# A change to a kernel

A Trainium2 kernel in raw Bass. Each change is traced through the code before it is run; then its result is given, and at the end why.

## The inputs

From the reference program:

~~~python
D_MODEL = 1024
BATCH = 1
SEQ = 512
DEPTH = 1
CHUNK = 64
Q_BLOCK = 128
D_FF = 2816
EPS = 1e-6
GLA_HEADS = 4
GLA_DK = 48
GLA_DV = 96
GLA_RANK = 16
GLA_GATE_NORM = 16.0
DIFF_HEADS = 4
DIFF_DQK = 48
DIFF_DV = 96
CONV_DIM = 256
CONV_WIDTH = 3
NUM_BUCKETS = 32
MAX_DISTANCE = 128
GLA_WIDTH = GLA_HEADS * GLA_DV
DIFF_WIDTH = DIFF_HEADS * DIFF_DV
MIX_WIDTH = GLA_WIDTH + DIFF_WIDTH + CONV_DIM
IN_SPLITS = (GLA_HEADS * GLA_DK, GLA_HEADS * GLA_DK, GLA_WIDTH, GLA_RANK, GLA_WIDTH,
             DIFF_HEADS * 2 * DIFF_DQK, DIFF_HEADS * 2 * DIFF_DQK, DIFF_WIDTH,
             CONV_DIM, CONV_DIM, CONV_DIM)
N_IN = 3088
kernel_name = "hybrid_gla_diffattn_shortconv_macaron"
_drawn_inputs = setup_inputs
def setup_inputs(seed: int = 0) -> dict:
    key = jax.random.key(seed)
    ks = jax.random.split(key, 32)
    f32 = jnp.float32
    def nrm(i, shape, scale):
        return jax.random.normal(ks[i], shape, f32) * scale
    def gain(i, shape):
        return 1.0 + 0.02 * jax.random.normal(ks[i], shape, f32)
    L = DEPTH
    return {
        "x": nrm(0, (BATCH, SEQ, D_MODEL), 1.0),
        "ffn1_norm": gain(1, (L, D_MODEL)),
        "ffn1_gate": nrm(2, (L, D_MODEL, D_FF), D_MODEL ** -0.5),
        "ffn1_up": nrm(3, (L, D_MODEL, D_FF), D_MODEL ** -0.5),
        "ffn1_down": nrm(4, (L, D_FF, D_MODEL), D_FF ** -0.5),
        "mix_norm": gain(5, (L, D_MODEL)),
        "w_in": nrm(6, (L, D_MODEL, N_IN), D_MODEL ** -0.5),
        "gla_gk_up": nrm(7, (L, GLA_RANK, GLA_HEADS * GLA_DK), GLA_RANK ** -0.5),
        "gla_gk_bias": nrm(8, (L, GLA_HEADS * GLA_DK), 0.1),
        "gla_norm": gain(9, (L, GLA_DV)),
        "diff_lambda_q1": nrm(10, (L, DIFF_DQK), 0.1),
        "diff_lambda_k1": nrm(11, (L, DIFF_DQK), 0.1),
        "diff_lambda_q2": nrm(12, (L, DIFF_DQK), 0.1),
        "diff_lambda_k2": nrm(13, (L, DIFF_DQK), 0.1),
        "diff_subln": gain(14, (L, DIFF_DV)),
        "rel_bias": nrm(15, (NUM_BUCKETS, DIFF_HEADS), 0.5),
        "conv_w": nrm(16, (L, CONV_WIDTH, CONV_DIM), CONV_WIDTH ** -0.5),
        "w_out": nrm(17, (L, MIX_WIDTH, D_MODEL), MIX_WIDTH ** -0.5),
        "ffn2_norm": gain(18, (L, D_MODEL)),
        "ffn2_gate": nrm(19, (L, D_MODEL, D_FF), D_MODEL ** -0.5),
        "ffn2_up": nrm(20, (L, D_MODEL, D_FF), D_MODEL ** -0.5),
        "ffn2_down": nrm(21, (L, D_FF, D_MODEL), D_FF ** -0.5),
        "final_norm": gain(22, (D_MODEL,)),
    }
def setup_inputs(seed=0):
    import zlib
    import numpy as np
    out = dict(_drawn_inputs(seed))
    spreads = {}
    factors = {'ffn1_norm': 4.591,
     'gla_gk_bias': 4.232,
     'gla_norm': 8.0,
     'diff_subln': 7.666,
     'ffn2_norm': 8.0,
     'final_norm': 2.822}
    for name, (base, spread) in spreads.items():
        noise = np.random.default_rng([zlib.crc32(name.encode()), seed]).standard_normal(out[name].shape)
        drawn = base * np.exp(spread * noise) if base else spread * noise
        out[name] = __import__('jax').numpy.asarray(drawn.astype(out[name].dtype))
    for name, factor in factors.items():
        out[name] = (out[name] * factor).astype(out[name].dtype)
    return out
~~~

## The kernel

This version passes the check below. Parts that the changes do not touch are left out, as marked.

~~~python
import math
from contextlib import ExitStack
import numpy as np
import concourse.bass as bass
from concourse import mybir
F32 = mybir.dt.float32
F32R = mybir.dt.float32r
U32 = mybir.dt.uint32
ACT = mybir.ActivationFunctionType
ALU = mybir.AluOpType
AX_X = mybir.AxisListType.X
P = 128
D = 1024
S = 512
FF = 2816
KT = D // P
FT = FF // P
NB = S // P
EPS = 1e-6
LAM_INIT = 0.8 - 0.6 * math.exp(0.0)
DK, DV, RANK = 48, 96, 16
HEADS = 4
CHUNK = 64
NCHUNK = S // CHUNK
GW = HEADS * DV
# ... lines 26 to 32 left out
T_DQK, T_GQ, T_GK, T_CONV = 0, 8, 10, 12
N_T = 18
MIX = ([("N", NAT_DV, k, n) for k, n in NAT_PARTS] + [("T", t) for t in range(T_CONV)]
# ... lines 36 to 40 left out
MX = DN1 + 2 * KT
# ... lines 42 to 45 left out
def hook(j, half):
    return 2 * j + half
# ... lines 48 to 56 stand in the diff
H_GTR = hook(25, 1)
LEVELS = [32, 16, 8, 4, 2, 1]
# ... lines 59 to 64 stand in the diff
    if s < MX or s >= DN2:
        return DNW
    kind = MIX[s - MX]
    return UPW if kind[0] == "T" else kind[3] * GW
def build_layer(nc, xT, up_w, down_w, t_w, nat_w, out_w, gains, gk_up, gk_bias, gla_gain, diff_gain,
                lam_qk, rel_bias, conv_w, onehot, decay_mats, level_masks, ident_c, out):
    tvec = nc.dram_tensor("bias_by_distance", (HEADS, P, 5 * P), F32, kind="Internal")
    with ExitStack() as ctx:
        def sb(name, shape, dt=F32, stack=ctx):
            return stack.enter_context(nc.sbuf_tensor(name, shape, dt))
        def sem(name):
            return ctx.enter_context(nc.semaphore(name))
        x = sb("x", [P, KT, S])
        xg_hi = sb("xg_hi", [P, KT, S], F32R)
        xg_lo = sb("xg_lo", [P, KT, S], F32R)
# ... lines 80 to 82 left out
        rinv = sb("rinv", [P, S])
        sq_sum = sb("sq_sum", [P, S])
        sq = sb("sq", [P, S])
        ones = sb("ones", [P, P])
        ident = sb("ident", [P, P])
# ... lines 88 to 94 stand in the diff
        gla_g = sb("gla_g", [P, DV])
        diff_g = sb("diff_g", [P, DV])
        with ExitStack() as st:
            onehot_s = sb("onehot_s", [32, 5 * P], stack=st)
            relb = sb("relb", [32, HEADS], stack=st)
            lamin = sb("lamin", [DK, 4], stack=st)
            lamprod = sb("lamprod", [DK, 2], stack=st)
        with ExitStack() as st:
            h_hi = sb("h_hi", [P, FT, S], F32R, stack=st)
            h_lo = sb("h_lo", [P, FT, S], F32R, stack=st)
            gate_s = sb("gate_s", [P, 2, S], stack=st)
            up_s = sb("up_s", [P, 2, S], stack=st)
        mixed_hi = sb("mixed_hi", [P, KT, S], F32R)
        mixed_lo = sb("mixed_lo", [P, KT, S], F32R)
        odiff = sb("odiff", [P, NB, GW])
        gqk = sb("gqk", [P, 4, S])
# ... lines 111 to 114 left out
        small = sb("small", [P, 160])
        bias_row = sb("bias_row", [P, 2 * P])
        gkup = sb("gkup", [P, 2 * P])
        with ExitStack() as st:
            dbias = sb("dbias", [P, HEADS, S], stack=st)
            dqk = sb("dqk", [P, 2, 2, S], stack=st)
            u = sb("u", [P, 3, 2, S], stack=st)
            pT = sb("pT", [P, 2, S], stack=st)
            dv = sb("dv", [P, NB, GW], stack=st)
        tv_s = dv[0:HEADS].rearrange("h b f -> h (b f)")[:, 0:5 * P]
        e_dec = sb("e_dec", [P, 8, S])
        a_comp = sb("a_comp", [P, 2, 2, NB, CHUNK])
        kd = sb("kd", [P, 2, NB, P])
        masks = sb("masks", [P, 7, CHUNK])
        lz = sb("lz", [P, 2, S])
# ... lines 130 to 135 left out
        ps = ctx.enter_context(nc.psum_tensor("ps", [P, 8, S], F32))
        ps8 = ps[:, 4:6, :].rearrange("p a (m t) -> p (a m) t", t=P)
        STAT = 7
        x_loaded = [sem(f"x_loaded{k}") for k in range(KT)]
        start_loaded = sem("start_loaded")
        mix_loaded, masks_loaded = sem("mix_loaded"), sem("masks_loaded")
        bias_stored = sem("bias_stored")
        bias_loaded = sem("bias_loaded")
        raw_loaded = [sem("raw_loaded0"), sem("raw_loaded1")]
        out_stored = sem("out_stored")
# ... lines 146 to 151 stand in the diff
        silu_done, h_ready = sem("silu_done"), sem("h_ready")
        h_hi_ready, h_lo_ready = sem("h_hi_ready"), sem("h_lo_ready")
        start_mm, start_act, start_dve, bias_mm = (sem(n) for n in ("start_mm", "start_act", "start_dve", "bias_mm"))
        tile_copied, nat_copied = sem("tile_copied"), sem("nat_copied")
        scores_ready, scores_read = sem("scores_ready"), sem("scores_read")
        max_ready, exp_ready = sem("max_ready"), sem("exp_ready")
        probs_ready, probsT_ready, probsT_copied = sem("probs_ready"), sem("probsT_ready"), sem("probsT_copied")
        pv_done, pv_copied = sem("pv_done"), sem("pv_copied")
        z_ready, z_act, z_added, logsig_ready = sem("z_ready"), sem("z_act"), sem("z_added"), sem("logsig_ready")
        expo_ready, decay_ready, products_ready = sem("expo_ready"), sem("decay_ready"), sem("products_ready")
# ... lines 162 to 165 left out
        onorm_rms, onorm_ready, final_ready = sem("onorm_rms"), sem("onorm_ready"), sem("final_ready")
# ... lines 167 to 176 left out
        def _(sp):
            def load(s, src, n=0):
                if not (isinstance(n, int) and s + n < 2):
                    sp.wait_ge(lo_ready, n + (s - 1))
                sp.dma_start(raw[:, slot(s), 0:slab_width(s)], src).then_inc(raw_loaded[slot(s)], 16)
            def load_ffn(f, up0, dn0):
                first = 1 if up0 == 0 else 0
                with sp.Fori(first, FT) as m:
                    for half in range(2):
                        load(up0 + half, up_w[f, m, half], 2 * m)
# ... lines 187 to 199 stand in the diff
            load_ffn(0, UP1, DN1)
            for j, kind in enumerate(MIX):
                if kind[0] == "T":
                    load(MX + j, t_w[kind[1]])
                else:
                    load(MX + j, nat_w[kind[1], :, kind[2] * GW:(kind[2] + kind[3]) * GW])
                if j == 1:
                    sp.wait_ge(bias_stored, 16)
            with sp.Fori(0, KT // 2) as i:
                for half in range(2):
# ... lines 210 to 226 stand in the diff
                rows = bass.AP(tvec, h * P * 5 * P + P - 1, [[5 * P - 1, P], [1, S]])
                pool.dma_start(dbias[:, h, :], rows).then_inc(bias_loaded, 16)
            for dst, src in ((dmat, decay_mats), (bias_row[:], gk_bias), (gkup[:], gk_up)):
# ... lines 230 to 235 stand in the diff
                pe.wait_ge(lo_ready, n + (s + 1))
            def three(out_ap, a, b, first, last):
                pe.matmul(out_ap, a[0], b[0], start=first, stop=False)
                pe.matmul(out_ap, a[0], b[1], start=False, stop=False)
# ... lines 240 to 254 stand in the diff
                for k in range(KT):
                    if first_use is not None:
                        pe.wait_ge(xg_lo_ready, first_use + k + 1)
# ... lines 258 to 260 left out
            def ffn_up(f, up0):
                phase = 2 * f
                def pair(i, b):
                    m = 2 * i + b
                    first = isinstance(i, int) and m == 0
                    n = 4 * i
                    if not (isinstance(i, int) and f == 0):
                        pe.wait_ge(gate_scaled, FT * f + m - 1)
                        pe.wait_ge(up_scaled, FT * f + m - 1)
                    g = up0 + 2 * b
# ... lines 271 to 281 stand in the diff
            def ffn_down(f, dn0):
                phase = 2 * f
                half = FT // 2
                def tile(m, b, n, first=False):
                    pe.wait_ge(sq_added, KT * (phase + 1) + m - 1)
# ... lines 287 to 297 left out
                    tile(b, b, 0, b == 0)
# ... lines 299 to 312 stand in the diff
                h, i = divmod(n, NB)
                w = (i + 1) * P
                if i == 0:
                    pe.wait_ge(tile_copied, T_DQK + 2 * h + 2)
# ... lines 317 to 362 left out
            def level(p, idx):
                lv = L_ORDER[idx]
                n = 7 * p + idx
                if n == 0:
                    pe.wait_ge(mix_hi_ready, 3)
                    pe.wait_ge(mix_lo_ready, 3)
                    pe.wait_ge(tile_copied, T_GK + 2)
                if idx == 0:
                    pe.wait_ge(decay_ready, NB * (p + 1))
                if n >= 2:
# ... lines 373 to 378 stand in the diff
                        for c in range(2):
                            t = slice(b * P + c * CHUNK, b * P + (c + 1) * CHUNK)
                            a = gqk[r, 2 + p, t] if lv == L_DIAG else e_dec[r, lv, t]
# ... lines 382 to 462 left out
            for j, kind in enumerate(MIX):
# ... lines 464 to 477 left out
                else:
# ... lines 479 to 483 left out
                    for b in range(NB):
                        for k in range(k0, k0 + nk):
                            if sec == NAT_DV and b == 0:
                                pe.wait_ge(xg_lo_ready, KT + k + 1)
# ... lines 488 to 491 left out
                        if b == 1:
                            side(hook(j, 0))
                    last.then_inc(slab_used, 1)
# ... lines 495 to 501 stand in the diff
                s = WO + b
                wait_slab(s, n)
                pe.wait_ge(sq_added, 2 * KT + m - 1)
# ... lines 505 to 512 left out
            with pe.Fori(1, KT // 2) as i:
                for b in range(2):
# ... lines 515 to 523 stand in the diff
                if not (isinstance(n, int) and s + n < 2):
                    act.wait_ge(slab_used, n + (s - 1))
# ... lines 526 to 562 stand in the diff
                for b in range(2):
                    pair(FT // 2 - 1, b)
            def ffn_down(f, dn0, gi):
                phase = 2 * f + 1
                def tile(i, b):
# ... lines 568 to 571 left out
                    if last:
                        split_hi(s + n + 2)
                        split_hi(s + n + 3)
                    else:
# ... lines 576 to 582 stand in the diff
                    for b in range(2):
# ... lines 584 to 600 stand in the diff
                if 0 <= n < UNITS:
# ... lines 602 to 605 left out
                    act.activation(pT[:, n % 2, 0:w], ps[:, 6, 0:w], ACT.Copy).then_inc(probsT_copied, 1)
# ... lines 607 to 611 left out
            def attention_exp(n):
                w = (n % NB + 1) * P
                act.wait_ge(max_ready, n + 1)
                for mp in range(2):
                    col = 8 * (n % 2) + mp
                    last = act.activation(u[:, n % 3, mp, 0:w], u[:, n % 3, mp, 0:w], ACT.Exp, scale=DK ** -0.5,
                                          bias=small[:, col + 2:col + 3], accum_out=small[:, col + 4:col + 5])
# ... lines 619 to 651 left out
            def side(hk):
                n = hk - H_ATT
                attention_copies(n - 2)
                if 0 <= n < UNITS:
                    attention_exp(n)
                if hk == H_Z:
                    log_sigmoid()
                if hk == H_ONORM:
                    output_rms(0, 1.0 / DV)
                if hk == H_OTR:
                    mixed_hi_copies(0, (3, 4, 5), (6, 7))
                for p in range(2):
                    if 0 <= hk - H_X[p] < NB:
                        decays(p, hk - H_X[p])
                    if hk == H_L[p] + 1:
                        act.wait_ge(kdT_ready, p + 1)
                        act.activation(kd[:, p, :, :], ps[:, 4 + 2 * p, :], ACT.Copy).then_inc(kd_copied, 1)
                if hk == H_O:
                    output_rms(1, 1.0 / (DV * DK))
                if hk == H_GTR:
                    mixed_hi_copies(3, (0, 1, 2), (4, 5))
                for c in range(2):
                    if hk == hook(23 + 3 * c, 1):
                        act.wait_ge(tile_copied, T_CONV + 3 * c + 3)
                        act.activation(mixed_hi[:, 6 + c, :], shared[:, 2, :], ACT.Copy).then_inc(mix_hi_ready, 1)
            n_nat = 0
            for j, kind in enumerate(MIX):
# ... lines 679 to 689 stand in the diff
                    dst = (dv, gv, ggate)[kind[1]]
                    for b in range(NB):
                        act.activation(dst[:, b, :], ps[:, b, 0:GW], ACT.Silu if kind[1] == NAT_GATE else ACT.Copy,
                                       scale=rnat[:, b:b + 1]).then_inc(nat_copied, 1)
                    n_nat += 1
                side(hook(j, 1))
            def out_tile(i, b):
                m = 2 * i + b
                if isinstance(i, int) and m >= KT - 2:
                    split_hi(WO + m + 2)
# ... lines 700 to 706 stand in the diff
                for b in range(2):
                    out_tile(i, b)
            for b in range(2):
# ... lines 710 to 716 stand in the diff
            def result(ins):
                ins.then_inc(dve_result, 1)
                made[0] += 1
                dve.wait_ge(dve_result, made[0])
            def split_lo(s, n=0):
                if isinstance(s, int) and s >= END:
                    return
                dve.wait_ge(hi_ready, n + (s + 1))
# ... lines 725 to 748 stand in the diff
                    n = 4 * i
# ... lines 750 to 778 stand in the diff
                for b in range(2):
                    pair(FT // 2 - 1, b)
            def update(k, bank, scale):
                dve.scalar_tensor_tensor(x[:, k, :], ps[:, bank, :], scale, x[:, k, :], ALU.mult, ALU.add)\
                    .then_inc(x_updated, 1)
            def ffn_down(f, dn0, gi):
                phase = 2 * f + 1
                def tile(i, b):
# ... lines 787 to 796 left out
                    if last:
# ... lines 798 to 804 stand in the diff
                    for b in range(2):
# ... lines 806 to 829 stand in the diff
                if t < T_GQ:
                    dst = dqk[:, (t // 2) % 2, t % 2, :]
                    if t >= 4:
                        dve.wait_ge(scores_ready, NB * (t // 2 - 1))
                elif t < T_CONV:
                    dst = gqk[:, t - T_GQ, :]
                else:
                    dst = shared[:, (t - T_CONV) % 3, :]
                    if t == T_CONV:
                        dve.wait_ge(expo_ready, 2 * NB)
                factor = shared[:, 3, :] if t in (T_CONV + 2, T_CONV + 5) else rinv[:]
                dve.wait_ge(slab_used, MX + j + 1)
                dve.tensor_tensor(dst, ps[:, t % 2, :], factor, ALU.mult).then_inc(tile_copied, 1)
# ... lines 843 to 845 left out
            def attention_max(n):
                h, i = divmod(n, NB)
                w = (i + 1) * P
                if n >= 3:
                    dve.wait_ge(probsT_ready, n - 2)
                dve.wait_ge(scores_ready, n + 1)
                col = 8 * (n % 2)
                for mp in range(2):
                    last = dve.tensor_tensor_reduce(
                        out=u[:, n % 3, mp, 0:w], in0=ps[:, 4 + mp, 0:w], in1=dbias[:, h, S - w:S], scale=1.0,
                        scalar=-3e38, op0=ALU.add, op1=ALU.max, accum_out=small[:, col + mp:col + mp + 1])
                last.then_inc(scores_read, 1)
                dve.wait_ge(scores_read, n + 1)
                dve.tensor_scalar(small[:, col + 2:col + 4], small[:, col:col + 2], -DK ** -0.5, None, ALU.mult)\
                    .then_inc(max_ready, 1)
            def attention_combine(n):
                w = (n % NB + 1) * P
                col = 8 * (n % 2)
                dve.wait_ge(exp_ready, n + 1)
                result(dve.reciprocal(small[:, col + 6:col + 8], small[:, col + 4:col + 6]))
                result(dve.tensor_tensor(small[:, col + 7:col + 8], small[:, col + 7:col + 8], lam[:, 3:4], ALU.mult))
                result(dve.tensor_scalar(u[:, n % 3, 1, 0:w], u[:, n % 3, 1, 0:w], small[:, col + 7:col + 8], None,
                                         ALU.mult))
                dve.scalar_tensor_tensor(u[:, n % 3, 0, 0:w], u[:, n % 3, 0, 0:w], small[:, col + 6:col + 7],
                                         u[:, n % 3, 1, 0:w], ALU.mult, ALU.subtract).then_inc(probs_ready, 1)
            def gates():
                dve.wait_ge(z_ready, 1)
                dve.tensor_tensor(glog[:, :, :], ps[:, 4:6, :].rearrange("p a (b f) -> p (a b) f", f=2 * P),
                                  bias_row[:, None, :].to_broadcast([P, NB, 2 * P]), ALU.add).then_inc(z_added, 1)
                dve.wait_ge(z_act, 3)
                dve.scalar_tensor_tensor(glog_flat, glog_flat, 0.0, gate_tmp,
                                         ALU.min, ALU.subtract).then_inc(logsig_ready, 1)
            def products(p):
# ... lines 879 to 890 stand in the diff
                    .then_inc(qb_ready, 1)
            def merge(p, idx):
                n = 7 * p + idx
                if n == 0:
                    dve.wait_ge(masks_loaded, 16)
# ... lines 896 to 901 stand in the diff
                mask = masks[:, L_ORDER[idx], :].bitcast(U32)[:, None, None, :].to_broadcast([P, 2, NB, CHUNK])
# ... lines 903 to 958 left out
            def convolution(c):
# ... lines 960 to 968 left out
                result(dve.tensor_tensor(y, y, rinv[:], ALU.mult))
            def conv_lo(c):
                dve.wait_ge(mix_hi_ready, (4, 8)[c])
# ... lines 972 to 980 stand in the diff
                    output_norm(0)
# ... lines 982 to 1002 left out
                for c in range(2):
                    if hk == hook(22 + 3 * c, 1):
                        convolution(c)
# ... lines 1006 to 1026 stand in the diff
                    split_lo(WO + m + 2)
                else:
# ... lines 1029 to 1035 stand in the diff
                for b in range(2):
                    out_tile(i, b)
            for b in range(2):
# ... lines 1039 to 1048 stand in the diff
    large = 8 + (np.log(np.maximum(n, 1).astype(np.float32) / np.float32(8)) / np.float32(math.log(16.0))
                 * np.float32(8)).astype(np.int32)
# ... lines 1051 to 1055 left out
    for lv, hs in enumerate(LEVELS):
# ... lines 1057 to 1065 left out
    for lv, hs in enumerate(LEVELS):
# ... lines 1067 to 1102 left out
    gains = np.stack([a[n].reshape(KT, P) for n, _ in order]).transpose(2, 0, 1)
# ... lines 1104 to 1130 left out
~~~

## The check

Each version is built for the chip and then run in the instruction-level simulator with its race detector on. The run must end, and the outputs must be finite and agree with the reference within bounds. A version can fail by a data race, a semaphore race, a deadlock, NaN or inf, wrong values, a read of memory that it has not written, or a refusal by the build. The simulator fills memory that was never written with NaN and refuses most reads of bytes that still belong to an earlier tile. The race detector takes semaphore waits and drains, with what follows from them, as order. Queue order serves between TensorE's matmuls and transposes, except in the row-tile case below; on another engine it does not order a compute instruction's write after an earlier compute instruction's read, whatever the distance. It also counts as data races, when nothing orders them, two engines on one PSUM bank and 32-partition quadrant, reads included; two matmuls from different row tiles of one tiling mode into one bank and quadrant; and two Pool instructions in which different Q7 cores both read or both write the same 16 partitions, the cores being counted from each operand's start partition. A wait on an engine's compute instruction covers its earlier compute instructions. Most reads of SBUF or PSUM bytes last written under another tensor's name are refused, padding included.

## Change 1, to the kernel above

~~~diff
--- before.py
+++ after.py
@@ -48,9 +48,9 @@
 H_ATT = hook(5, 0)
 UNITS = HEADS * NB
 H_Z = hook(13, 0)
-H_X = [hook(14, 1), hook(18, 1)]
-H_L = [hook(17, 0), hook(21, 0)]
-H_ONORM = hook(14, 1)
+H_X = [hook(14, 1), hook(18, 0)]
+H_L = [hook(17, 0), hook(20, 1)]
+H_ONORM = hook(15, 0)
 H_OTR = hook(16, 0)
 H_U = hook(22, 0)
 H_O = hook(24, 0)
@@ -59,6 +59,7 @@
 L_DIAG, L_CUM, L_SUF = 6, 6, 7
 L_ORDER = [L_DIAG] + list(range(6))
 L_SPLIT = 3
+FINAL_ON_DVE = [True, True, False, True, True, False, True, True]
 def slab_width(s):
     if s < DN1 or WO <= s < DN2:
         return UPW
@@ -88,7 +89,7 @@
         gain = sb("gain", [P, 4, KT])
         eps_t = sb("eps_t", [P, 1])
         one_t = sb("one_t", [P, 1])
-        zero_t = sb("zero_t", [P, 1])
+        root_scrap = sb("root_scrap", [P, 1])
         rnat = sb("rnat", [P, NB])
         lam = sb("lam", [P, 4])
         convw = sb("convw", [P, 2, 3])
@@ -146,6 +147,9 @@
         consts_set = sem("consts_set")
         hi_ready, lo_ready, slab_used = sem("hi_ready"), sem("lo_ready"), sem("slab_used")
         x_updated, squared, sq_added = sem("x_updated"), sem("squared"), sem("sq_added")
+        diag_ready, products_q_ready = sem("diag_ready"), sem("products_q_ready")
+        final_squared, xgain_ready = sem("final_squared"), sem("xgain_ready")
+        gain_loaded, pool_final = sem("gain_loaded"), sem("pool_final")
         xg_hi_ready, xg_lo_ready = sem("xg_hi_ready"), sem("xg_lo_ready")
         stat_ready, rms_ready, rinv_ready = sem("stat_ready"), sem("rms_ready"), sem("rinv_ready")
         gate_scaled, up_scaled = sem("gate_scaled"), sem("up_scaled")
@@ -187,13 +191,10 @@
                 with sp.Fori(0, KT) as m:
                     for half in range(2):
                         load(dn0 + half, down_w[f, m, half], 2 * m)
-            sp.dma_start(gain[:], gains).then_inc(start_loaded, 16)
-            sp.dma_start(x[:, 0, :], xT[0]).then_inc(x_loaded[0], 16)
             load(0, up_w[0, 0, 0])
-            for k in range(1, KT):
+            for k in range(KT):
                 sp.dma_start(x[:, k, :], xT[k]).then_inc(x_loaded[k], 16)
-                if k == 4:
-                    load(1, up_w[0, 0, 1])
+            load(1, up_w[0, 0, 1])
             for dst, src in ((ident[:], ident_c), (onehot_s[:], onehot), (relb[:], rel_bias), (lamin[:], lam_qk),
                              (convw[:], conv_w), (gla_g[:], gla_gain), (diff_g[:], diff_gain)):
                 sp.dma_start(dst, src).then_inc(start_loaded, 16)
@@ -210,17 +211,38 @@
                     load(WO + half, out_w[2 * i + half], 2 * i)
             load_ffn(1, UP2, DN2)
             for k in range(KT):
-                sp.wait_ge(final_ready, k + 1)
+                on_dve = sum(FINAL_ON_DVE[:k + 1])
+                sp.wait_ge(final_ready if FINAL_ON_DVE[k] else pool_final, on_dve if FINAL_ON_DVE[k] else k + 1 - on_dve)
                 sp.dma_start(out[k], x[:, k, :]).then_inc(out_stored, 16)
             sp.wait_ge(out_stored, 16 * KT)
         @block.gpsimd
         def _(pool):
+            def square_tile(phase, k):
+                n = KT * phase
+                if isinstance(k, int) and k == 0:
+                    if phase:
+                        pool.wait_ge(stat_ready, 2 * phase)
+                    pool.tensor_tensor(sq_sum[:], x[:, 0, :], x[:, 0, :], ALU.mult).then_inc(sq_added, 1)
+                    return
+                pool.wait_ge(sq_added, n + k)
+                pool.tensor_tensor(sq[:], x[:, k, :], x[:, k, :], ALU.mult).then_inc(squared, 1)
+                pool.wait_ge(squared, (n - phase) + k)
+                pool.tensor_tensor(sq_sum[:], sq_sum[:], sq[:], ALU.add).then_inc(sq_added, 1)
+            def square_phase(phase):
+                pool.wait_ge(x_updated, KT * (phase - 1) + 1)
+                square_tile(phase, 0)
+                with pool.Fori(1, KT) as k:
+                    pool.wait_ge(x_updated, k + (KT * (phase - 1) + 1))
+                    square_tile(phase, k)
             pool.memset(ones[:], 1.0 / D).then_inc(consts_set, 1)
             pool.memset(eps_t[:], EPS).then_inc(consts_set, 1)
             pool.memset(one_t[:], 1.0).then_inc(consts_set, 1)
-            pool.memset(zero_t[:], 0.0).then_inc(consts_set, 1)
-            pool.wait_ge(start_dve, 1)
+            for k in range(KT):
+                pool.wait_ge(x_loaded[k], 16)
+                square_tile(0, k)
+            pool.wait_ge(start_dve, 2)
             pool.dma_start(tvec.ap(), tv_s[:, None, :].to_broadcast([HEADS, P, 5 * P])).then_inc(bias_stored, 16)
+            square_phase(1)
             pool.wait_ge(bias_stored, 16)
             pool.wait_ge(slab_used, MX)
             for h in range(HEADS):
@@ -230,6 +252,18 @@
                 pool.dma_start(dst, src).then_inc(mix_loaded, 16)
             pool.wait_ge(pv_done, UNITS)
             pool.dma_start(masks[:], level_masks).then_inc(masks_loaded, 16)
+            for p in range(2):
+                pool.wait_ge(decay_ready, NB * (p + 1))
+                pool.wait_ge(tile_copied, T_GK + 2)
+                for lv, hs in enumerate(LEVELS):
+                    e, g = (a.rearrange("p (n two h) -> p n two h", two=2, h=hs)[:, :, 1, :]
+                            for a in (e_dec[:, lv, :], gqk[:, p, :]))
+                    pool.tensor_tensor(e, e, g, ALU.mult).then_inc(products_q_ready, 1)
+            square_phase(2)
+            pool.wait_ge(rinv_ready, 4)
+            for k in range(KT):
+                if not FINAL_ON_DVE[k]:
+                    pool.tensor_tensor(x[:, k, :], x[:, k, :], rinv[:], ALU.mult).then_inc(pool_final, 1)
         @block.tensor
         def _(pe):
             def wait_slab(s, n=0):
@@ -240,15 +274,25 @@
                 return pe.matmul(out_ap, a[1], b[0], start=False, stop=last)
             def part(s, lo, hi):
                 return w_hi[:, slot(s), lo:hi], w_lo[:, slot(s), lo:hi]
-            def stats(phase, natural):
+            def start_products():
+                pe.wait_ge(start_loaded, 16 * 7)
+                for lo, hi in ((0, S), (S, 5 * P)):
+                    last = pe.matmul(ps[0:HEADS, 5 + lo // S, 0:hi - lo], relb[:], onehot_s[:, lo:hi],
+                                     start=True, stop=True)
+                last.then_inc(bias_mm, 1)
+                pe.wait_ge(start_dve, 1)
+                pe.matmul(ps[:, 4, 0:2], ones[0:DK, :], lamprod[:], start=True, stop=True).then_inc(start_mm, 1)
+            def mean_squares(phase):
                 pe.wait_ge(sq_added, KT * (phase + 1))
-                if not natural:
-                    last = pe.matmul(ps[:, STAT, :], ones[:], sq_sum[:], start=True, stop=True)
-                else:
-                    pe.wait_ge(rms_ready, phase + 1)
-                    for b in range(NB):
-                        last = pe.matmul(ps[:, STAT, b:b + 1], sq_sum[:, b * P:(b + 1) * P], ones[:, 0:1],
-                                         start=True, stop=True)
+                for b in range(NB):
+                    last = pe.matmul(ps[:, STAT, b:b + 1], sq_sum[:, b * P:(b + 1) * P], ones[:, 0:1],
+                                     start=True, stop=True)
+                last.then_inc(stat_ready, 1)
+            def spread_rms(phase):
+                pe.wait_ge(diag_ready, phase + 1)
+                for b in range(NB):
+                    last = pe.matmul(ps[:, STAT, b * P:(b + 1) * P], ones[:], rinv[:, b * P:(b + 1) * P],
+                                     start=True, stop=True)
                 last.then_inc(stat_ready, 1)
             def product(s, bank, first_use, n=0):
                 wait_slab(s, n)
@@ -271,11 +315,15 @@
                     last = product(g, b, KT * phase if first else None, n)
                     last.then_inc(slab_used, 1)
                     if first:
-                        stats(phase, False)
+                        mean_squares(phase)
                     last = product(g + 1, 2 + b, None, n)
                     last.then_inc(slab_used, 1)
-                for b in range(2):
-                    pair(0, b)
+                    if first:
+                        spread_rms(phase)
+                pair(0, 0)
+                if f == 0:
+                    start_products()
+                pair(0, 1)
                 with pe.Fori(1, FT // 2) as i:
                     for b in range(2):
                         pair(i, b)
@@ -299,14 +347,6 @@
                 with pe.Fori(1, KT // 2) as i:
                     for b in range(2):
                         tile(2 * i + b, b, 4 * i)
-            pe.wait_ge(start_loaded, 16 * 8)
-            pe.wait_ge(consts_set, 4)
-            for lo, hi in ((0, S), (S, 5 * P)):
-                last = pe.matmul(ps[0:HEADS, 5 + lo // S, 0:hi - lo], relb[:], onehot_s[:, lo:hi],
-                                 start=True, stop=True)
-            last.then_inc(bias_mm, 1)
-            pe.wait_ge(start_dve, 2)
-            pe.matmul(ps[:, 4, 0:2], ones[0:DK, :], lamprod[:], start=True, stop=True).then_inc(start_mm, 1)
             ffn_up(0, UP1)
             ffn_down(0, DN1)
             def attention_scores(n):
@@ -373,6 +413,7 @@
                     pe.wait_ge(level_merged, n - 1)
                 if idx:
                     pe.wait_ge(products_ready, 6 * p + lv + 1)
+                    pe.wait_ge(products_q_ready, 6 * p + lv + 1)
                 for hd in range(2):
                     r = slice(64 * hd, 64 * hd + DK)
                     for b in range(NB):
@@ -495,7 +536,7 @@
                     if k0 + nk == KT:
                         n_nat += 1
                     if j < 2:
-                        stats(1, j == 1)
+                        (mean_squares, spread_rms)[j](1)
                 side(hook(j, 1))
             order = [3, 4, 5, 0, 1, 2, 6, 7]
             def out_tile(m, b, n, first=False):
@@ -515,9 +556,11 @@
                     out_tile(2 * i + b, b, 2 * i)
             ffn_up(1, UP2)
             ffn_down(1, DN2)
-            stats(3, False)
+            mean_squares(3)
+            spread_rms(3)
         @block.scalar
         def _(act):
+            act.dma_start(gain[:], gains).then_inc(gain_loaded, 16)
             def split_hi(s, n=0):
                 if isinstance(s, int) and s >= END:
                     return
@@ -526,37 +569,50 @@
                 act.wait_ge(raw_loaded[slot(s)], 8 * n + loads(s))
                 w = slab_width(s)
                 act.activation(w_hi[:, slot(s), 0:w], raw[:, slot(s), 0:w], ACT.Copy).then_inc(hi_ready, 1)
-            def norm_tile(phase, k, gi):
-                act.wait_ge(sq_added, KT * phase + k) if not (isinstance(k, int) and phase == 0 and k == 0) else None
-                act.activation(sq[:], x[:, k, :], ACT.Square).then_inc(squared, 1)
-                if gi is not None:
-                    act.activation(xg_hi[:, k, :], x[:, k, :], ACT.Copy, scale=gain[:, gi, bass.ds(k, 1)])\
-                        .then_inc(xg_hi_ready, 1)
-            def rms(count, dst, src):
-                act.wait_ge(stat_ready, count)
-                act.activation(dst, src, ACT.Sqrt, bias=eps_t[:]).then_inc(rms_ready, 1)
+            def operand_hi(phase, k, gi):
+                act.activation(xg_hi[:, k, :], x[:, k, :], ACT.Copy, scale=gain[:, gi, bass.ds(k, 1)])\
+                    .then_inc(xg_hi_ready, 1)
+            def final_square(k):
+                act.wait_ge(sq_added, 3 * KT + k)
+                act.activation(sq[:], x[:, k, :], ACT.Square).then_inc(final_squared, 1)
+                act.wait_ge(final_squared, k + 1)
+                act.activation(x[:, k, :], x[:, k, :], ACT.Copy, scale=gain[:, 3, bass.ds(k, 1)])\
+                    .then_inc(xgain_ready, 1)
+            def load_sqrt_table():
+                act.activation(root_scrap[:], eps_t[:], ACT.Sqrt)
+            def root(phase):
+                act.wait_ge(stat_ready, 2 * phase + 1)
+                act.activation(rnat[:], ps[:, STAT, 0:NB], ACT.Sqrt, bias=eps_t[:]).then_inc(rms_ready, 1)
+            def copy_rms(phase):
+                act.wait_ge(stat_ready, 2 * phase + 2)
+                act.activation(rinv[:], ps[:, STAT, :], ACT.Copy).then_inc(rinv_ready, 1)
             def ffn_up(f, up0):
                 def pair(i, b, first=False):
                     m = 2 * i + b
                     n = 4 * i
                     s = up0 + 2 * b
                     last = isinstance(i, int) and m == FT - 1
-                    if last:
-                        split_hi(s + n + 2)
-                    else:
-                        split_hi(s + 2, n)
+                    def next_hi(c):
+                        if last:
+                            split_hi(s + n + c)
+                        else:
+                            split_hi(s + c, n)
+                    next_hi(2)
                     if first:
-                        rms(1 + 3 * f, rinv[:], ps[:, STAT, :])
+                        root(2 * f)
+                        next_hi(3)
+                        copy_rms(2 * f)
                     act.wait_ge(gate_scaled, FT * f + m + 1)
                     act.activation(gate_s[:, b, :], gate_s[:, b, :], ACT.Silu).then_inc(silu_done, 1)
-                    if last:
-                        split_hi(s + n + 3)
-                    else:
-                        split_hi(s + 3, n)
+                    if not first:
+                        next_hi(3)
                     act.wait_ge(h_ready, FT * f + m + 1)
                     act.activation(h_hi[:, m, :], up_s[:, b, :], ACT.Copy).then_inc(h_hi_ready, 1)
-                for b in range(2):
-                    pair(0, b, b == 0)
+                pair(0, 0, True)
+                if f == 0:
+                    act.wait_ge(start_mm, 1)
+                    act.activation(lam[:, 0:2], ps[:, 4, 0:2], ACT.Exp, scale=float(D)).then_inc(start_act, 1)
+                pair(0, 1)
                 with act.Fori(1, FT // 2 - 1) as i:
                     for b in range(2):
                         pair(i, b)
@@ -576,7 +632,11 @@
                         split_hi(s + 2, n)
                         split_hi(s + 3, n)
                     act.wait_ge(x_updated, KT * (phase - 1) + m + 1)
-                    norm_tile(phase, m, gi)
+                    if gi is None:
+                        final_square(m)
+                    else:
+                        operand_hi(phase, m, gi)
+                load_sqrt_table()
                 for b in range(2):
                     tile(0, b)
                 with act.Fori(1, KT // 2 - 1) as i:
@@ -584,17 +644,15 @@
                         tile(i, b)
                 for b in range(2):
                     tile(KT // 2 - 1, b)
-            act.wait_ge(start_loaded, 16 * 8)
-            act.wait_ge(x_loaded[0], 16)
-            norm_tile(0, 0, 0)
-            split_hi(0)
-            for k in range(1, KT):
+            act.wait_ge(consts_set, 3)
+            load_sqrt_table()
+            act.wait_ge(gain_loaded, 16)
+            for k in range(KT):
                 act.wait_ge(x_loaded[k], 16)
-                norm_tile(0, k, 0)
-                if k == 4:
-                    split_hi(1)
-            act.wait_ge(start_mm, 1)
-            act.activation(lam[:, 0:2], ps[:, 4, 0:2], ACT.Exp, scale=float(D)).then_inc(start_act, 1)
+                operand_hi(0, k, 0)
+                if k == 0:
+                    split_hi(0)
+            split_hi(1)
             ffn_up(0, UP1)
             ffn_down(0, DN1, 1)
             def attention_copies(n):
@@ -679,11 +737,11 @@
                 side(hook(j, 0))
                 split_hi(MX + j + 2)
                 if j < 2:
-                    rms(2 + j, rinv[:] if j == 0 else rnat[:], ps[:, STAT, :] if j == 0 else ps[:, STAT, 0:NB])
+                    (root, copy_rms)[j](1)
                 if kind[0] == "N" and kind[2] + kind[3] == KT:
                     act.wait_ge(slab_used, MX + j + 1)
                     if kind[1] == NAT_DV:
-                        act.wait_ge(rinv_ready, 3)
+                        act.wait_ge(diag_ready, 2)
                         act.wait_ge(bias_stored, 16)
                     if kind[1] == NAT_GATE:
                         act.wait_ge(logsig_ready, 1)
@@ -700,7 +758,8 @@
                 else:
                     split_hi(WO + b + 2, 2 * i)
                 act.wait_ge(x_updated, KT + m + 1)
-                norm_tile(2, m, 2)
+                operand_hi(2, m, 2)
+            load_sqrt_table()
             for b in range(2):
                 out_tile(0, b)
             with act.Fori(1, KT // 2 - 1) as i:
@@ -710,7 +769,8 @@
                 out_tile(KT // 2 - 1, b)
             ffn_up(1, UP2)
             ffn_down(1, DN2, None)
-            rms(5, rinv[:], ps[:, STAT, :])
+            root(3)
+            copy_rms(3)
         @block.vector
         def _(dve):
             made = [0]
@@ -725,24 +785,25 @@
                 w = slab_width(s)
                 dve.tensor_tensor(w_lo[:, slot(s), 0:w], raw[:, slot(s), 0:w], w_hi[:, slot(s), 0:w],
                                   ALU.subtract).then_inc(lo_ready, 1)
-            def norm_tile(phase, k, gi):
-                n = KT * phase
-                dve.wait_ge(squared, n + k + 1)
+            def operand_lo(phase, k, gi):
+                dve.wait_ge(xg_hi_ready, KT * phase + k + 1)
+                dve.scalar_tensor_tensor(xg_lo[:, k, :], x[:, k, :], gain[:, gi, bass.ds(k, 1)], xg_hi[:, k, :],
+                                         ALU.mult, ALU.subtract).then_inc(xg_lo_ready, 1)
+            def final_sum(k):
+                dve.wait_ge(final_squared, k + 1)
                 if isinstance(k, int) and k == 0:
-                    if phase:
-                        dve.wait_ge(stat_ready, (0, 1, 3, 4)[phase])
+                    dve.wait_ge(stat_ready, 6)
                     dve.tensor_copy(sq_sum[:], sq[:]).then_inc(sq_added, 1)
                 else:
-                    dve.wait_ge(sq_added, n + k)
+                    dve.wait_ge(sq_added, 3 * KT + k)
                     dve.tensor_tensor(sq_sum[:], sq_sum[:], sq[:], ALU.add).then_inc(sq_added, 1)
-                if gi is not None:
-                    dve.wait_ge(xg_hi_ready, n + k + 1)
-                    dve.scalar_tensor_tensor(xg_lo[:, k, :], x[:, k, :], gain[:, gi, bass.ds(k, 1)], xg_hi[:, k, :],
-                                             ALU.mult, ALU.subtract).then_inc(xg_lo_ready, 1)
-            def invert(count, t):
-                dve.wait_ge(rms_ready, count)
-                dve.reciprocal(t, t).then_inc(rinv_ready, 1)
-                dve.wait_ge(rinv_ready, count)
+            def invert(phase):
+                dve.wait_ge(rms_ready, phase + 1)
+                result(dve.reciprocal(rnat[:], rnat[:]))
+                for b in range(NB):
+                    last = dve.tensor_scalar(rinv[:, b * P:(b + 1) * P], ident[:], rnat[:, b:b + 1], float(D),
+                                             ALU.mult, ALU.mult)
+                last.then_inc(diag_ready, 1)
             def ffn_up(f, up0):
                 def pair(i, b, first=False):
                     m = 2 * i + b
@@ -750,29 +811,34 @@
                     s = up0 + 2 * b
                     c = FT * f + m + 1
                     last = isinstance(i, int) and m == FT - 1
+                    def next_lo(d):
+                        if last:
+                            split_lo(s + n + d)
+                        else:
+                            split_lo(s + d, n)
                     if first:
-                        split_lo(s + 2, n)
-                        invert(1 + 3 * f, rinv[:])
+                        next_lo(2)
+                        invert(2 * f)
+                        next_lo(3)
+                        dve.wait_ge(rinv_ready, 2 * f + 1)
                     dve.wait_ge(slab_used, n + (s + 1))
                     dve.tensor_tensor(gate_s[:, b, :], ps[:, b, :], rinv[:], ALU.mult).then_inc(gate_scaled, 1)
-                    if last:
-                        split_lo(s + n + 2)
-                    elif not first:
-                        split_lo(s + 2, n)
+                    if not first:
+                        next_lo(2)
                     dve.wait_ge(slab_used, n + (s + 2))
                     dve.tensor_tensor(up_s[:, b, :], ps[:, 2 + b, :], rinv[:], ALU.mult).then_inc(up_scaled, 1)
-                    if last:
-                        split_lo(s + n + 3)
-                    else:
-                        split_lo(s + 3, n)
+                    if not first:
+                        next_lo(3)
                     dve.wait_ge(silu_done, c)
                     dve.wait_ge(up_scaled, c)
                     dve.tensor_tensor(up_s[:, b, :], gate_s[:, b, :], up_s[:, b, :], ALU.mult).then_inc(h_ready, 1)
                     dve.wait_ge(h_hi_ready, c)
                     dve.tensor_tensor(h_lo[:, m, :], up_s[:, b, :], h_hi[:, m, :], ALU.subtract)\
                         .then_inc(h_lo_ready, 1)
-                for b in range(2):
-                    pair(0, b, b == 0)
+                pair(0, 0, True)
+                if f == 0:
+                    start()
+                pair(0, 1)
                 with dve.Fori(1, FT // 2 - 1) as i:
                     for b in range(2):
                         pair(i, b)
@@ -798,7 +864,10 @@
                         split_lo(s + n + 3)
                     else:
                         split_lo(s + 3, n)
-                    norm_tile(phase, m, gi)
+                    if gi is None:
+                        final_sum(m)
+                    else:
+                        operand_lo(phase, m, gi)
                 for b in range(2):
                     tile(0, b)
                 with dve.Fori(1, KT // 2 - 1) as i:
@@ -806,24 +875,25 @@
                         tile(i, b)
                 for b in range(2):
                     tile(KT // 2 - 1, b)
-            dve.wait_ge(start_loaded, 16 * 8)
-            result(dve.tensor_scalar(diff_g[:], diff_g[:], 1.0 - LAM_INIT, None, ALU.mult))
-            result(dve.tensor_scalar(gla_g[:], gla_g[:], DK ** -0.5, None, ALU.mult))
-            norm_tile(0, 0, 0)
-            split_lo(0)
-            for k in range(1, KT):
-                norm_tile(0, k, 0)
-                if k == 4:
-                    split_lo(1)
-            result(dve.tensor_tensor(lamprod[:], lamin[:, 0:4:2], lamin[:, 1:4:2], ALU.mult))
-            dve.wait_ge(bias_mm, 1)
-            for lo, hi in ((0, S), (S, 5 * P)):
-                last = dve.tensor_scalar(tv_s[:, lo:hi], ps[0:HEADS, 5 + lo // S, 0:hi - lo], DK ** 0.5, None, ALU.mult)
-            last.then_inc(start_dve, 1)
-            dve.memset(small[:], 0.0).then_inc(start_dve, 1)
-            dve.wait_ge(start_act, 1)
-            result(dve.tensor_tensor(lam[:, 2:3], lam[:, 0:1], lam[:, 1:2], ALU.subtract))
-            result(dve.tensor_scalar(lam[:, 3:4], lam[:, 2:3], LAM_INIT, None, ALU.add))
+            for k in range(KT):
+                operand_lo(0, k, 0)
+                if k == 0:
+                    split_lo(0)
+            split_lo(1)
+            dve.wait_ge(start_loaded, 16 * 7)
+            def start():
+                dve.tensor_tensor(lamprod[:], lamin[:, 0:4:2], lamin[:, 1:4:2], ALU.mult).then_inc(start_dve, 1)
+                dve.tensor_scalar(diff_g[:], diff_g[:], 1.0 - LAM_INIT, None, ALU.mult)
+                dve.tensor_scalar(gla_g[:], gla_g[:], DK ** -0.5, None, ALU.mult)
+                dve.memset(small[:], 0.0)
+                dve.wait_ge(bias_mm, 1)
+                for lo, hi in ((0, S), (S, 5 * P)):
+                    last = dve.tensor_scalar(tv_s[:, lo:hi], ps[0:HEADS, 5 + lo // S, 0:hi - lo], DK ** 0.5, None,
+                                             ALU.mult)
+                last.then_inc(start_dve, 1)
+                dve.wait_ge(start_act, 1)
+                result(dve.tensor_tensor(lam[:, 2:3], lam[:, 0:1], lam[:, 1:2], ALU.subtract))
+                result(dve.tensor_scalar(lam[:, 3:4], lam[:, 2:3], LAM_INIT, None, ALU.add))
             ffn_up(0, UP1)
             ffn_down(0, DN1, 1)
             def copy_tile(t, j):
@@ -879,12 +949,9 @@
                 dve.wait_ge(decay_ready, NB * (p + 1))
                 dve.wait_ge(tile_copied, T_GK + 2)
                 for lv, hs in enumerate(LEVELS):
-                    for half in range(2):
-                        e = e_dec[:, lv, :].rearrange("p (n two h) -> p n two h", two=2, h=hs)[:, :, half, :]
-                        g = gqk[:, 2 + p if half == 0 else p, :]
-                        g = g.rearrange("p (n two h) -> p n two h", two=2, h=hs)[:, :, half, :]
-                        last = dve.tensor_tensor(e, e, g, ALU.mult)
-                    last.then_inc(products_ready, 1)
+                    e, g = (a.rearrange("p (n two h) -> p n two h", two=2, h=hs)[:, :, 0, :]
+                            for a in (e_dec[:, lv, :], gqk[:, 2 + p, :]))
+                    dve.tensor_tensor(e, e, g, ALU.mult).then_inc(products_ready, 1)
                 ends = e_dec[:, L_CUM, :].rearrange("p (n c) -> p n c", c=CHUNK)[:, :, CHUNK - 1]
                 dve.tensor_copy(small[:, 32 + 8 * p:40 + 8 * p], ends)
                 dve.tensor_tensor(e_dec[:, L_SUF, :], e_dec[:, L_SUF, :], gqk[:, 2 + p, :], ALU.mult)\
@@ -896,6 +963,7 @@
                     result(dve.memset(a_comp[:], 0.0))
                 dve.wait_ge(level_ready, n + 1)
                 if idx == 0:
+                    dve.wait_ge(products_q_ready, 6 * (p + 1))
                     dve.tensor_tensor(gqk[:, p, :], e_dec[:, L_CUM, :], gqk[:, p, :], ALU.mult).then_inc(qb_ready, 1)
                 c0 = level_bank(n)
                 data = ps[:, c0:c0 + 2, 0:NB * CHUNK].rearrange("p a (b t) -> p a b t", t=CHUNK)
@@ -972,9 +1040,6 @@
                 dve.tensor_tensor(mixed_lo[:, 6 + c, :], shared[:, 2, :], mixed_hi[:, 6 + c, :], ALU.subtract)\
                     .then_inc(mix_lo_ready, 1)
             def side(hk):
-                n = hk - H_ATT
-                if 0 <= n - 1 < UNITS:
-                    attention_combine(n - 1)
                 if hk == H_Z:
                     gates()
                 if hk == H_ONORM:
@@ -1006,21 +1071,24 @@
                     if hk == hook(23 + 3 * c, 1):
                         conv_lo(c)
             for j, kind in enumerate(MIX):
-                hk = hook(j, 0)
-                if 0 <= hk - H_ATT < UNITS:
-                    attention_max(hk - H_ATT)
-                side(hk)
-                hk = hook(j, 1)
-                if kind[0] == "T":
-                    copy_tile(kind[1], j)
-                if 0 <= hk - H_ATT < UNITS:
-                    attention_max(hk - H_ATT)
-                split_lo(MX + j + 2)
-                if j < 2:
-                    invert(2 + j, rinv[:] if j == 0 else rnat[:])
+                for half in range(2):
+                    hk = hook(j, half)
+                    n = hk - H_ATT
+                    if 0 <= n - 1 < UNITS:
+                        attention_combine(n - 1)
+                    if half and kind[0] == "T":
+                        copy_tile(kind[1], j)
+                    if 0 <= n < UNITS:
+                        attention_max(n)
+                    if half:
+                        split_lo(MX + j + 2)
+                    side(hk)
+                if j == 0:
+                    invert(1)
+                if j == 1:
+                    dve.wait_ge(rinv_ready, 2)
                 if j == 3:
                     attention_bias()
-                side(hk)
             def out_tile(i, b):
                 m = 2 * i + b
                 if isinstance(i, int) and m >= KT - 2:
@@ -1029,7 +1097,7 @@
                     split_lo(WO + b + 2, 2 * i)
                 dve.wait_ge(slab_used, 2 * i + (WO + b + 1))
                 update(m, 2 + b, 1.0)
-                norm_tile(2, m, 2)
+                operand_lo(2, m, 2)
             for b in range(2):
                 out_tile(0, b)
             with dve.Fori(1, KT // 2 - 1) as i:
@@ -1039,10 +1107,13 @@
                 out_tile(KT // 2 - 1, b)
             ffn_up(1, UP2)
             ffn_down(1, DN2, None)
-            invert(5, rinv[:])
+            invert(3)
+            dve.wait_ge(stat_ready, 8)
+            dve.wait_ge(xgain_ready, KT)
+            dve.wait_ge(rinv_ready, 4)
             for k in range(KT):
-                dve.scalar_tensor_tensor(x[:, k, :], x[:, k, :], gain[:, 3, k:k + 1], rinv[:], ALU.mult, ALU.mult)\
-                    .then_inc(final_ready, 1)
+                if FINAL_ON_DVE[k]:
+                    dve.tensor_tensor(x[:, k, :], x[:, k, :], rinv[:], ALU.mult).then_inc(final_ready, 1)
 def distance_onehot():
     rel = np.arange(-(S - 1), P + 1)
     n = np.abs(rel)
~~~

### Trace

1. The hunks in order.
 - H_X, H_L, H_ONORM hooks move; FINAL_ON_DVE is added (six True, False at k=2 and 5).
 - zero_t becomes root_scrap; seven semaphores are added.
 - SP: the gains load moves to the ACT queue, x loads are reordered, and the stores wait on final_ready or pool_final.
 - Pool: squares for phases 0, 1, 2; the odd halves of the level products; two final tiles.
 - PE: mean_squares and spread_rms replace stats, and the inline start matmuls move into start_products.
 - ACT: operand_hi, final_square, root, copy_rms, load_sqrt_table.
 - DVE: operand_lo, final_sum, invert by diagonal, start() moved into ffn_up, side and merge reordered.

2. Pool squares, phase 0. k=0 writes sq_sum and raises sq_added to 1. k=1: `pool.wait_ge(sq_added, n + k)` is 1, sq is written, squared becomes 1; `squared, (n - phase) + k` is 1; sq_added becomes 2. k=7: waits 7, squared 7, sq_added 8. Rewriting sq at k=2 follows the add that read it through sq_added>=2. Phase 1: n=8, squared target 7+k, so k=1 waits 8, which matches. Phase 2: 14+k, and k=1 waits 15, which matches. Inside the Fori, `(n - phase) + k` is the same expression.

3. Phase 1 start: `pool.wait_ge(stat_ready, 2 * phase)` is 2, raised by spread_rms(0), later in queue than mean_squares(0), which read sq_sum. Phase 3's sums are on DVE and ACT: DVE waits stat_ready 6. ACT's final_square(0) waits sq_added 24, meaning Pool has finished with sq in phase 2. Then k=1 waits 25, DVE's copy of sq. These close.

4. Does Pool write x while others read it? Phase 1's x[0] is read by Pool after x_updated 1. DVE overwrites x in out projection for phase 2: is Pool's phase 1 read of x done? PE's mean_squares(1) waits sq_added 16, and out tile 0 is later on PE; DVE waits slab_used for it. In ffn_down(0), does update write x[0] before phase 0's Pool read? PE's mean_squares(0) in pair(0,0) waits sq_added 8, and the update follows. The second FFN's update against phase 2 is the same through sq_added 24. ACT's and DVE's xg reads of x before updates: x is updated by DVE after xg_lo of its own queue; ACT's xg_hi read precedes operand_lo by xg_hi_ready. For DVE's own earlier read of x, the update's slab wait passes through PE's xg_lo_ready. Closed.

5. `sq_added` waits elsewhere: PE's ffn_down tile waits `KT * (phase + 1) + m - 1` with phase=2f: f=0, 8+m-1. At m=1 it waits 8, at m=7 it waits 14. Previously sq_added meant DVE had consumed the bank (m-2) tile through update; now Pool's sq_added 8+m-1 means x_updated of tile m-2. The update read the PSUM bank, so bank reuse is still ordered through x_updated, then Pool, then sq_added. Can Pool advance? Pool needs stat_ready 2, bias_stored dma issue after start_dve 2; these come from pair(0,0) and from start() right after it. No cycle there. The out projection waits 16+m-1, supplied by square_phase(2), after Pool's products.

6. Pool's masks dma waits pv_done 16, then products p=0 wait decay_ready 4 and tile_copied T_GK+2=12. DVE's merge needs products_q_ready 6(p+1) and PE's level idx needs 6p+lv+1. Does Pool reach it before PE blocks? Pool's queue waits after square_phase(1): bias_stored 16, slab_used MX, mix_loaded dmas (none waited), pv_done UNITS. Attention starts at hook(5,0)=10, ends near 26 plus a lag of two or three; H_L[0] is 34. Level bars come later than pv_done on PE. No cycle. bias_stored is by DMA before square_phase(1).

7. Product operands: e = e_dec[:, lv, odd half], g = gqk[:, p, odd]. The old code used `2 + p if half == 0 else p`, the same mapping. Pool and DVE write disjoint halves; the levels read both after both waits. `merge` idx 0 rewrites gqk[:, p] after products_q_ready 6(p+1). L_CUM=6 is not among the levels 0..5. The next pair's decays overwrite e_dec[lv], ACT: its wait is in the left-out decays lines; formerly ordering over DVE products followed from PE's level reads, which also wait products_q_ready. H_X[1] is hook(18,0)=36 and H_L[0]=34, where the level reads of p=0 start. The ACT waits lie in unshown lines; H_X[1] moved one earlier, and H_L[1] from 42 to 41. The relation H_X[0]=29, H_L[0]=34 has gap five; H_X[1]=36, H_L[1]=41 also five. The e_dec overwrite guard cannot be seen.

8. Does Pool's row-group view matter: Pool pairs reading or writing the same partitions with different cores? All start at partition 0. Core-to-partition matches. Pool's SBUF-only operands are legal.

9. Pool chain within a core: products have no dependence on each other. square_tile(2, 0) writes sq_sum after stat_ready 4 from spread_rms(1). Final Pool tiles: `pool.wait_ge(rinv_ready, 4)`, raised by copy_rms(3) on ACT; ACT's xgain writes precede it on the same engine, covered by the check's rule. DVE's reads of x in final tiles differ. DVE waits xgain_ready 8, rinv_ready 4.

10. rinv: who reads it while the diagonal overwrites? Phase 0: DVE's invert writes diag to rinv, diag_ready 1; PE spread_rms(0) waits diag_ready>=1, reads rinv as moving operand, stat_ready 2; ACT copies ps[STAT] into rinv after stat_ready 2, rinv_ready 1; DVE waits `2 * f + 1` = 1. Phase 1: invert(1) needs rms_ready 2, rinv_ready 2 after. Phase 2 (f=1): root(2), wait 3. Phase 3: 4. Before invert(1), DVE itself read rinv in ffn_up(0); DVE write after own read needs a chain: rms_ready 2 comes from root(1), from stat_ready 3, from sq_added 16 and the whole FFN. Closed. Phase 2's diag after phase 1's readers copy_tile and convolution, ordered through the out projection. The final readers close by stores.
 Does rms of the diagonal scale? ones=1/D, diag = rinv·D, so each column gives rinv[b·P+t]. Four matmuls into columns of one STAT bank, each start=True with disjoint columns and no accumulation. Data is kept.

11. Bank 7 conflict: PE spread_rms writes STAT while ACT's root read it: diag_ready follows rms_ready. mean_squares(1) writes STAT after rms read by copy_rms(0): rinv_ready 1 feeds DVE, then PE. Removal of `pe.wait_ge(rms_ready, phase + 1)` is thereby covered.

12. ffn_up order at pair(0,0): PE product g, mean_squares, product g+1, spread_rms. Product g+1 waits lo_ready of s+1=slab 1; DVE split_lo(1) is before ffn_up. ACT: next_hi(2) waits slab_used 1, raw 2; root; next_hi(3) waits slab_used 2; copy_rms waits stat_ready 2. DVE: next_lo(2), invert, next_lo(3), rinv wait. PE's spread_rms needs diag_ready, from invert, before next_lo(3), fine. DVE's next_lo(3) needs hi_ready 4, ACT's next_hi(3) precedes copy_rms. No cycle. SP's load of slab 2+ waits lo_ready; fine.

13. start_products runs between pair(0,0) and pair(0,1), writing banks 5, 6 and 4. Up/gate banks are 0 to 3. lamprod: DVE start() writes it with start_dve 1, PE waits `start_dve, 1`. Pool waits start_dve 2. PE's ones come from Pool; consts_set is no longer waited on PE, but sq_added 8 follows the memsets on Pool. DVE: ident is covered by start_loaded 112 before ffn_up. relb and lamin, seven loads: ident, onehot, relb, lamin, convw, gla, diff = 7. Good. But onehot_s, relb, lamin and lamprod sit in `with ExitStack() as st`, closed before h_hi is allocated: h_hi shares those bytes.

14. Does h_hi overwrite them before PE reads? ACT in pair(0,0) writes `h_hi[:, m, :]`, m=0, bytes 0 to 2047 per partition of that region, and DVE writes h_lo[0]. onehot_s is 5·128·4 = 2560 bytes at the region's start on 32 partitions, then relb 16, lamin 16, lamprod 8. h_hi row m=0 covers bytes 0 to 2047, inside onehot_s. ACT's h_hi write for m=0 waits h_ready 1, needing only PE's pair(0,0). PE's start_products reads onehot_s after pair(0,0) in its queue. Nothing orders the ACT write after that read: h_ready follows DVE's slab_used 2, whose matmuls precede spread_rms; rinv_ready follows spread_rms; start_products follows it. ACT's start_mm wait comes after pair(0,0).

15. Is the overlap real? After the stack exits, the allocator frees the bytes; the next stack allocates h_hi first. Whether the freed range is reused is what the nesting is for: in the second case h_hi and its mates, at 22·512·4 = 45056 bytes each, likewise precede mixed_hi. With stack allocation, h_hi starts at onehot_s's address. In time, the PE read of onehot_s comes right after spread_rms, while ACT's write needs copy_rms, two DVE multiplies, Silu and another multiply. The read is therefore likely earlier, so the values could be right, yet unordered. Row m=1 (2048 to 4095) covers the rest plus lamprod, but pair(0,1) on ACT follows start_mm.

16. Does any wait close it? ACT before h_hi[0]: `gate_scaled`, `h_ready`; DVE before h_ready: slab_used 2, silu_done, up_scaled, rinv_ready 1. None is raised by start_products; bias_mm and start_mm are waited in DVE's start(), after pair(0,0), and by ACT after it. If onehot_s were still written under its own name, a late read would also be of another tensor's bytes.

17. Remaining: root_scrap is written repeatedly by ACT alone, unread. tv_s lies in dv; could dv alias h_hi/h_lo too, if its stack follows freed space? The second stack (h_hi, h_lo, gate_s, up_s) closes before mixed_hi; mixed_hi (16384), mixed_lo and odiff follow at the same base, so dv comes later still. Offsets from the base: mixed 32768, odiff 6144, gqk 8192, then unseen tensors, small, bias_row, gkup, dbias 8192, dqk 8192, u 12288, pT 4096, dv. Small's memset and tv_s thus fall on h rows near m=23 or beyond h_hi, in h_lo's early rows. small lies after about 47104 bytes plus unseen ones, thus in h_lo, which starts at 45056: h_lo[0] and [1] occupy 45056 to 49151. DVE's `dve.memset(small[:], 0.0)` in start() comes after h_lo[0] was written and before its later rows. Also small would be overwritten by h_lo afterwards, leaving its zeroes lost under its name.

18. The same move concerns the passing version's start, where these ran before ffn_up, so if small aliases h_lo, h_lo would also have overwritten small there, and that version passes. The printed blocks open `st` and close it, and mixed_hi after the second block reuses h's space, for space reasons: h takes 98304 bytes. small's columns are written before use in the attention lines shown, so the passing code does not settle it.

19. Forecast: the start tensors' space is handed to h_hi, and moving start_products behind pair(0,0) leaves ACT's first h_hi write unordered with PE's read of onehot_s. Race detection counts it whatever the timing. The main uncertainty is the allocator's placement of h_hi. A data race is expected first.

Verdict before the run: it fails with a data race (chance of passing: 17 in 100).

### Result

The version failed with a data race.

~~~text
RaceCondition: Single-core race (core 0)
WRITE(h_hi) without proper synchronization with prior op READ(onehot_s) which is PE instruction #57, but this WRITE is only synchronized with PE instructions through #56.
Prior Instruction I-469 :  PE Matmult wait:S[start_loaded]>=112 out=[dt.float32@ps_set+2560:[[4096, 4], [1, 512]]] in=[dt.float32@onehot_s_set:[[640, 32], [1, 512]], dt.float32@relb_set:[[4, 32], [1, 4]]] start_tensor_calc=True stop_tensor_calc=True tile_size=(32, 32) tile_position=(0, 0) 
Current Instruction I-3059 : ACT Activation wait:S[h_ready]>=1 out=[dt.float32r@h_hi_set:[[11264, 128], [1, 512]]] in=[dt.float32@up_s_set:[[1024, 128], [1, 512]], 0, 1, 0] func=ActivationFunctionType.Copy  update:S[h_hi_ready]++1
~~~

## Trying a fix

Step 14 found it: ACT's write to `h_hi`, waiting for `h_ready` 1, is ordered through PE #56, while PE #57 reads `onehot_s`. ACT needs `bias_mm` 1 before that write. `start_mm` would deadlock: it needs `start_dve` 1 from DVE's `start()`, which follows `h_hi_ready` 1.

~~~diff
--- before.py
+++ after.py
@@ -608,4 +608,6 @@
                         next_hi(3)
                     act.wait_ge(h_ready, FT * f + m + 1)
+                    if first:
+                        act.wait_ge(bias_mm, 1)
                     act.activation(h_hi[:, m, :], up_s[:, b, :], ACT.Copy).then_inc(h_hi_ready, 1)
                 pair(0, 0, True)
~~~

`bias_mm` rises after both matmuls that read `onehot_s` and `relb`, and they need no `h_hi`, so no cycle arises. The later rows are held by `start_mm`, which also covers `lamin` and `lamprod`. In the second FFN the wait already holds. The remaining risk is a hidden second fault: the guard on `e_dec` before the second pair's decays, the placement of `small` and `tv_s`, and the moved hooks rest on left-out lines. Chance of passing: 66 in 100.

The patched version passed the check.

The run confirms the cause and that the wait on `bias_mm` closes no cycle. The patch cures the fault by ordering ACT's first `h_hi` row after both matmuls that read `onehot_s`. It gives up the freedom of that write, and of what waits for it, to overlap them. Moving those matmuls ahead of `spread_rms(0)` on PE might also serve, untried. No hunk was tested alone, and the patched version was not run on a chip.

## Why change 1 failed

The deciding rule, that a write must be ordered after an earlier read on another engine, comes from the message and the check. The Trainium skill's architecture overview calls unsynchronised access a real hazard.

Before the change, ACT waited for `start_mm` ahead of `ffn_up`, so every `h_hi` write followed the start reads.

On a chip the matmul would probably read first, since ACT's write still needs a copy, multiplies and a Silu; not run.

The trace in hindsight. Steps 14 to 16 decided it: byte range, both engines' order, and no wait fed by `start_products`. The message names exactly the pair that step 14 gives, and the run bears out the shared bytes that step 15 left to the allocator.

False words:
- Step 1, "seven semaphores are added": six are, `diag_ready`, `products_q_ready`, `final_squared`, `xgain_ready`, `gain_loaded` and `pool_final`.
- Step 1, "side and merge reordered": nothing in `merge` is reordered; it only gains the wait on `products_q_ready`.
- Step 15, "h_hi and its mates, at 22·512·4 = 45056 bytes each": only `h_hi` and `h_lo` are; `gate_s` and `up_s` take 4096 each.
- Step 17, "h rows near m=23": `h_hi` ends at row 21; offset 47104 lies in `h_lo` row 1. Its "in h_lo's early rows" is also false for `tv_s`: on the step's own base the printed sizes alone put `dv` at offset 82560 or later, which is row 18 of `h_lo` or beyond.

Steps 7, 17 and 18 rested on left-out lines. The patched version keeps the `small` memset, the `tv_s` write and the hook moves, so the simulator finds none of those doubts a fault there.

To carry over. When start-up work is moved behind the first iteration of a loop, check which buffers it reads were freed to a later allocation, and whether the first write there waits for those reads rather than only for the work issued just before them.
